# A change to a kernel

A Trainium2 kernel in Tile. Each change is traced through the code before it is run; then its result is given, and at the end why.

## The inputs

From the reference program:

~~~python
D_MODEL = 1024
BATCH = 1
SEQ = 1024
DEPTH = 2
N_A_LAYERS = DEPTH // 2
N_B_LAYERS = DEPTH - N_A_LAYERS
GLA_HEADS = 4
GLA_KEY_DIM = D_MODEL // 2
GLA_VAL_DIM = D_MODEL
GLA_HK = GLA_KEY_DIM // GLA_HEADS
GLA_HV = GLA_VAL_DIM // GLA_HEADS
GLA_GATE_RANK = 16
GLA_GATE_NORM = 16.0
GLA_CHUNK = 64
A_PROJ = 2 * GLA_KEY_DIM + 2 * GLA_VAL_DIM + GLA_GATE_RANK
SWA_HEAD_DIM = 64
SWA_Q_HEADS = D_MODEL // SWA_HEAD_DIM
SWA_GROUP = 8
SWA_KV_HEADS = SWA_Q_HEADS // SWA_GROUP
WINDOW = 128
BLOCK = 128
KV_PROJ = 2 * SWA_KV_HEADS * SWA_HEAD_DIM
REL_BUCKETS = 32
REL_MAX_DIST = 128
D_FF = 4 * D_MODEL
EPS = 1e-6
NEG = -1e30
kernel_name = "yoco_gla_swa_sink_hybrid"
_drawn_inputs = setup_inputs
def setup_inputs(seed: int = 0) -> dict:
    key = jax.random.key(seed)
    ks = jax.random.split(key, 20)
    f32 = jnp.float32
    def w(k, shape, fan_in, scale=1.0):
        return jax.random.normal(k, shape, f32) * (scale * fan_in ** -0.5)
    def gain(k, shape):
        return 1.0 + 0.02 * jax.random.normal(k, shape, f32)
    return {
        "x": jax.random.normal(ks[0], (BATCH, SEQ, D_MODEL), f32),
        "a_w_in": w(ks[1], (N_A_LAYERS, D_MODEL, A_PROJ), D_MODEL),
        "a_w_gk2": w(ks[2], (N_A_LAYERS, GLA_GATE_RANK, GLA_KEY_DIM), GLA_GATE_RANK),
        "a_b_gk": 0.1 * jax.random.normal(ks[3], (N_A_LAYERS, GLA_KEY_DIM), f32),
        "a_onorm": gain(ks[4], (N_A_LAYERS, GLA_HV)),
        "a_w_out": w(ks[5], (N_A_LAYERS, GLA_VAL_DIM, D_MODEL), GLA_VAL_DIM),
        "kv_norm": gain(ks[6], (D_MODEL,)),
        "w_kv": w(ks[7], (D_MODEL, KV_PROJ), D_MODEL),
        "b_w_q": w(ks[8], (N_B_LAYERS, D_MODEL, SWA_Q_HEADS * SWA_HEAD_DIM), D_MODEL),
        "b_sinks": 0.5 * jax.random.normal(ks[9], (N_B_LAYERS, SWA_Q_HEADS), f32),
        "b_w_out": w(ks[10], (N_B_LAYERS, SWA_Q_HEADS * SWA_HEAD_DIM, D_MODEL), D_MODEL),
        "rel_table": 0.5 * jax.random.normal(ks[11], (REL_BUCKETS, SWA_Q_HEADS), f32),
        "ln_mix": gain(ks[12], (DEPTH, D_MODEL)),
        "ln_mlp": gain(ks[13], (DEPTH, D_MODEL)),
        "w_up": w(ks[14], (DEPTH, D_MODEL, D_FF), D_MODEL),
        "w_down": w(ks[15], (DEPTH, D_FF, D_MODEL), D_FF, scale=0.5),
        "ln_final": gain(ks[16], (D_MODEL,)),
    }
def setup_inputs(seed=0):
    import zlib
    import numpy as np
    out = dict(_drawn_inputs(seed))
    spreads = {}
    factors = {'a_onorm': 5.334, 'kv_norm': 8.0, 'b_sinks': 23.581, 'ln_mlp': 3.782, 'ln_final': 8.064}
    for name, (base, spread) in spreads.items():
        noise = np.random.default_rng([zlib.crc32(name.encode()), seed]).standard_normal(out[name].shape)
        drawn = base * np.exp(spread * noise) if base else spread * noise
        out[name] = __import__('jax').numpy.asarray(drawn.astype(out[name].dtype))
    for name, factor in factors.items():
        out[name] = (out[name] * factor).astype(out[name].dtype)
    return out
~~~

## The kernel

This version passes the check below. Parts that the changes do not touch are left out, as marked.

~~~python
import math
from contextlib import ExitStack
import concourse.bass as bass
import concourse.tile as tile
from concourse import mybir
from concourse.masks import make_identity
from concourse._compat import with_exitstack
F32 = mybir.dt.float32
F32R = mybir.dt.float32r
U32 = mybir.dt.uint32
U8 = mybir.dt.uint8
AF = mybir.ActivationFunctionType
ALU = mybir.AluOpType
P = 128
D = 1024
T = 1024
NT = T // P
KD = D // P
HALF = 512
# ... lines 20 to 23 left out
FF = 4096
NF = FF // P
HEADS = 16
HD = 64
# ... lines 28 to 40 left out
def kernel_body(
    ctx: ExitStack,
    tc: tile.TileContext,
    x, a_w_in, a_w_gk2, a_b_gk, a_onorm, a_w_out, kv_norm, w_kv, b_w_q, b_sinks,
    b_w_out, rel_table, ln_mix, ln_mlp, w_up, w_down, ln_final, one_hot, out,
):
    nc = tc.nc
    const = ctx.enter_context(tc.tile_pool(name="const", bufs=1))
    raws = ctx.enter_context(tc.tile_pool(name="raws", bufs=3))
    wts = ctx.enter_context(tc.tile_pool(name="wts", bufs=12))
    acts = ctx.enter_context(tc.tile_pool(name="acts", bufs=36))
    stats = ctx.enter_context(tc.tile_pool(name="stats", bufs=24))
    dram = ctx.enter_context(tc.tile_pool(name="dram", bufs=1, space=bass.MemoryType.DRAM))
    psum = ctx.enter_context(tc.tile_pool(name="psum", bufs=2, space=bass.MemoryType.PSUM))
    def raw_block(shape, name):
        return raws.tile(shape, F32, tag="raw", name=name)
    def wt_block(shape, name):
        return wts.tile(shape, F32R, tag="wt", name=name)
    def act_block(shape, name, dt=F32):
        return acts.tile(shape, dt, tag="act", name=name)
    def stat(name, n=8):
        return stats.tile([P, n], F32, tag="stat", name=name)
    def bank(tag, name, shape=None):
        return psum.tile(shape or [P, HALF], F32, tag=tag, name=name)
# ... lines 65 to 69 left out
    def transpose(*args):
        ins = nc.tensor.transpose(*args)
        if pinned["PE"]:
            tc.keep_in_program_order(ins)
    nc.scalar.preload_act_table_set("natural_log_exp_and_others")
    ident = const.tile([P, P], F32, name="ident")
    make_identity(nc, ident)
    def split(src, shape, name, alloc, lo_eng):
        hi = alloc(shape, f"{name}_hi")
        lo = alloc(shape, f"{name}_lo")
        nc.scalar.copy(hi, src)
        lo_eng.tensor_sub(lo, src, hi.bitcast(F32))
        return hi, lo
    def mm3(ps, lhs, rhs, first, last, **kw):
        matmul(ps, lhsT=lhs[0], rhs=rhs[0], start=first, stop=False, **kw)
        matmul(ps, lhsT=lhs[0], rhs=rhs[1], start=False, stop=False, **kw)
        matmul(ps, lhsT=lhs[1], rhs=rhs[0], start=False, stop=last, **kw)
    def rstd_of(ss, n, name):
        v = stat(f"{name}_v", 1)
        r = stat(f"{name}_r", 1)
# ... lines 90 to 94 left out
        nc.vector.tensor_scalar(t, t, -0.5, 1.5, ALU.mult, ALU.add)
        nc.vector.tensor_mul(r, r, t)
        return r
    def gain_rows(vec, name):
        g = act_block([P, D], name)
        nc.sync.dma_start(g, vec.partition_broadcast(P))
# ... lines 101 to 108 stand in the diff
            return self.part(k, half, 0, HALF)
        def tok(self, k, t):
            return self.part(k, t // 4, (t % 4) * P, (t % 4 + 1) * P)
    def scaled(h, gain, name):
        hs = act_block([P, D], f"{name}_hs")
        ss = stat(f"{name}_ss", 1)
        nc.scalar.activation(hs, h, AF.Square, accum_out=ss)
        r = rstd_of(ss, D, name)
        if gain is None:
            nc.gpsimd.tensor_scalar(hs, h, r, 1.0, ALU.mult, ALU.mult)
        else:
            nc.vector.scalar_tensor_tensor(hs, h, r, gain, ALU.mult, ALU.mult)
        return hs
    def norm_tile(hn, t, h, gain, name):
# ... lines 123 to 128 stand in the diff
                k = q * 4 + j
                transpose(ps[:, j * P:(j + 1) * P], hs[:, k * P:(k + 1) * P], ident)
            pv = ps.rearrange("p (k c) -> p k c", k=4)
            for j in range(2):
                src = pv[:, 2 * j:2 * j + 2, :]
                hi = hn.hi[half][2 * q + j][:, :, c:c + P]
                nc.scalar.copy(hi, src)
                nc.vector.tensor_sub(hn.lo[half][2 * q + j][:, :, c:c + P], src, hi.bitcast(F32))
    def load_cols(w, c0, c1, name):
        raw = raw_block([P, KD, c1 - c0], f"{name}_raw")
        nc.sync.dma_start(raw, w[:, c0:c1].rearrange("(k p) c -> p k c", p=P))
        return raw
    def load_rows(w, k, name):
        raw = raw_block([P, D], f"{name}_raw")
        nc.sync.dma_start(raw, w[k * P:(k + 1) * P, :])
        return raw
    def proj_weights(w, name, k0, k1, in_acts):
        parts = []
        for k in range(k0, k1):
            alloc = (lambda s, nm: act_block(s, nm, F32R)) if k in in_acts else wt_block
            parts.append(split(load_rows(w, k, f"{name}{k}"), [P, D], f"{name}{k}", alloc,
# ... lines 150 to 153 left out
    hn = Normed("hna")
    x_in = {}
    def x_load(t, alloc):
        x_in[t] = alloc([P, D], f"x{t}")
        nc.sync.dma_start(x_in[t], xv[t * P:(t + 1) * P, :])
    x_load(0, act_block)
    g_mix0 = gain_rows(ln_mix[0], "g_mix0")
    x_load(1, act_block)
    def x_norm(t):
        norm_tile(hn, t, x_in[t], g_mix0, "na")
# ... lines 164 to 166 left out
    for t in range(2, 4):
        x_load(t, act_block)
    gla_ctx = ExitStack()
    small = gla_ctx.enter_context(tc.tile_pool(name="gla", bufs=3))
    glr_raw = raw_block([P, KD, 16], "glr_raw")
    nc.sync.dma_start(glr_raw, w_in[:, 3072:3088].rearrange("(k p) c -> p k c", p=P))
    glr_w = small.tile([P, KD, 32], F32R, name="glr_w", bufs=1)
    gk2_raw = raw_block([32, 512], "gk2_raw")
# ... lines 175 to 177 left out
    glrT = act_block([P, T], "glrT", F32R)
# ... lines 179 to 182 left out
    not_first = small.tile([P, HALF], U8, name="not_first", bufs=1)
# ... lines 184 to 190 left out
    for i in range(2):
        a = small.tile([P, P], F32, name=f"attn_sb{i}", bufs=1)
        nc.gpsimd.memset(a, 0.0)
        attn_sb.append(a)
    def glr_part(half, c0, c1):
        ps = bank("x2", f"glr_ps{half}_{c0}")[:32, 0:c1 - c0]
        for k in range(KD):
            hi, lo = hn.part(k, half, c0, c1)
            matmul(ps, lhsT=glr_w[:, k, :], rhs=hi, start=(k == 0), stop=False)
            matmul(ps, lhsT=glr_w[:, k, :], rhs=lo, start=False, stop=(k == KD - 1))
        s = slice(half * HALF + c0, half * HALF + c1)
# ... lines 202 to 206 left out
    class Head:
# ... lines 208 to 212 left out
        def decay(self, half):
            h = self.h
            s = slice(half * HALF, (half + 1) * HALF)
            t1, t2, t3 = (e[:, s] for e in self.e)
# ... lines 217 to 241 left out
    def og_split(t, tags=("x2", "x2")):
        ogT = (act_block([P, KD, P], f"ogTh{t}", F32R), act_block([P, KD, P], f"ogTl{t}", F32R))
        for q in range(2):
# ... lines 245 to 249 left out
            hi = ogT[0][:, q * 4:(q + 1) * 4, :]
# ... lines 251 to 255 left out
    def vg_weights(h):
        parts = []
        for q in range(4):
            raw = raw_block([P, 2, 512], f"wvg{h}_{q}_raw")
            rows = w_in[q * 256:(q + 1) * 256, :]
# ... lines 261 to 280 left out
    hs = {t: scaled(x_in[t], g_mix0, f"na{t}") for t in (2, 3)}
    ps_qk = []
    for half in range(2):
        ps_qk.append([bank("mm", f"q0_{half}"), bank("sc", f"k0_{half}")])
        for i in range(2):
            c0, c1 = i * 256, (i + 1) * 256
# ... lines 287 to 304 left out
    for h in range(GLA_HEADS):
# ... lines 306 to 324 left out
        for e, src in enumerate((qtv[:, :, 0, :], q_odd)):
# ... lines 326 to 345 left out
            sg = small.tile([P, 256], F32, tag="s1", name=f"sg{h}_{n}")
# ... lines 347 to 354 left out
        def inner(n, v, sg):
# ... lines 356 to 363 left out
            ah = small.tile([P, 2, P], F32R, tag="at", name=f"ah{h}_{n}", bufs=1)
            nc.scalar.copy(ah[:, 0], at)
            nc.vector.tensor_sub(ah[:, 1], at, ah[:, 0].bitcast(F32))
            v2 = (v[:, 0], v[:, 1])
            po = bank("x2", f"o{h}_{n}", [P, 256])
            mm3(po, (ah[:, 0], ah[:, 1]), v2, True, n == 0)
            if n > 0:
                ts = slice(n * P, (n + 1) * P)
                mm3(po, (qp[:, ts], ql[:, ts]), state["split"], False, True)
            if n + 1 < NT:
                pst = bank("tp", f"st{h}_{n}", [P, 256])
# ... lines 375 to 382 left out
                nc.scalar.copy(sh[:, 0], s_new)
                nc.vector.tensor_sub(sh[:, 1], s_new, sh[:, 0].bitcast(F32))
                state.update(full=s_new, split=(sh[:, 0], sh[:, 1]))
# ... lines 386 to 391 left out
        kn = [act_block([P, NT, P], f"kn{h}_{i}", F32R) for i in range(2)]
        for q in range(2):
            ps = bank("tp", f"kn{h}_{q}")
            for j in range(4):
                n = q * 4 + j
                transpose(ps[:, j * P:(j + 1) * P], kp[:, n * P:(n + 1) * P], ident)
            ks = slice(q * 4, (q + 1) * 4)
            pv = ps.rearrange("p (k c) -> p k c", k=4)
            nc.scalar.copy(kn[0][:, ks, :], pv)
            nc.vector.tensor_sub(kn[1][:, ks, :], pv, kn[0][:, ks, :].bitcast(F32))
        for n in range(1, NT):
# ... lines 403 to 405 left out
        if h == GLA_HEADS - 1:
            og_first = og_split(0, ("sc", "mm"))
        inner(NT - 1, *prev)
    gla_ctx.close()
    def proj_tile(lhs, wo, h, name, ks):
        ps = [bank(("mm", "sc")[half], f"{name}_{half}") for half in range(2)]
        k0 = ks[0][0]
        for kk in ks:
            for half in range(2):
                s = slice(half * HALF, (half + 1) * HALF)
# ... lines 416 to 418 left out
        for half in range(2):
            s = slice(half * HALF, (half + 1) * HALF)
            nc.vector.tensor_add(h[:, s], h[:, s], ps[half])
    K_ALL = (range(0, 3), range(3, KD))
    class Blocks:
        NAMES = ("b11", "b21", "b22", "t1", "t2", "t3", "t4")
        def __init__(self, name):
            self.name, self.tiles = name, {}
        def alloc(self, op, j):
            self.tiles[op, j] = [act_block([P, 2, HALF], f"{self.name}_{op}{w}{j}", F32R) for w in ("h", "l")]
        def cols(self, op, k):
            return tuple(z[:, k % 2, :] for z in self.tiles[op, k // 2])
        def first_half(self, t, hs):
            if t == 0:
# ... lines 433 to 438 stand in the diff
                for i in range(4):
                    k = q * 4 + i
                    transpose(ps[:, i * P:(i + 1) * P], hs[:, k * P:(k + 1) * P], ident)
                pv = ps.rearrange("p (k c) -> p k c", k=4)
                for j in range(2):
# ... lines 444 to 449 stand in the diff
                for op in ("b22", "t1", "t2", "t3", "t4"):
                    self.alloc(op, j)
# ... lines 452 to 481 stand in the diff
        for t in range(NT):
            if t < len(begun):
                ht = begun[t]
            else:
                ht = act_block([P, D], f"{name}h{t}")
                nc.sync.dma_start(ht, res_of(t))
            lhs = nxt
            if t + 1 < NT:
                nxt = lhs_of(t + 1)
            proj_tile(lhs, wo, ht, f"{name}{t}", K_ALL[1:] if t < len(begun) else K_ALL)
            nc.sync.dma_start(mlp.h_in[t * P:(t + 1) * P, :], ht)
# ... lines 493 to 504 stand in the diff
        PAIRS = NF // 2
        GROUPS = (3, 3, 3, 3, 2, 2)
# ... lines 507 to 525 stand in the diff
            for f in (2 * p, 2 * p + 1):
                r = self.extra([P, KD, P], f"wu{self.layer}_{f}")
# ... lines 528 to 534 stand in the diff
                st["s"] = [raw_block([P, 2, 4, P], f"s{self.layer}_{p}_{i}") for i in range(2)]
                s1, s2, s3, s4 = (z[:, i] for z in st["s"] for i in range(2))
                nc.vector.tensor_add(s1, a21, a22)
                nc.vector.tensor_sub(s2, s1, a11)
                nc.vector.tensor_sub(s3, a11, a21)
                nc.vector.tensor_sub(s4, a12, s2)
            src = {"a11": a11, "a12": a12, "a22": a22}.get(op)
# ... lines 542 to 559 stand in the diff
            self.up_c11(st)
        def up_c1(self, st):
            nc.scalar.copy(st["u"][0][:, 0:HALF], st["x"])
        def up_c11(self, st):
            c11 = st["u"][0][:, 0:HALF]
            nc.vector.tensor_add(c11, c11, st["z"])
        def up(self, p):
            ly = self.layer
            begun = p in self.pairs
# ... lines 569 to 580 stand in the diff
            nc.scalar.copy(u2[:, hi], y)
            self.up_product(x, self.up_op(p, "s2"), "t2", False, False)
            nc.scalar.copy(u1[:, hi], x)
            if not begun:
                st["z"] = bank("x2", f"uz{ly}_{p}")
                self.up_product(st["z"], self.up_op(p, "a12"), "b21", True, True)
                self.up_c11(st)
            self.up_product(x, self.up_op(p, "s3"), "t3", False, False)
            nc.vector.tensor_add(u2[:, hi], u2[:, hi], x)
            self.up_product(y, self.up_op(p, "s4"), "b22", False, True)
            nc.vector.tensor_add(u1[:, hi], u1[:, hi], y)
            self.up_product(x, self.up_op(p, "a22"), "t4", False, True)
# ... lines 593 to 646 stand in the diff
                a, b = pr.ops(prod, alloc)
                mm3(ps, (a[:, 0, s], a[:, 1, s]), (b[:, 0, :], b[:, 1, :]), first and i == 0,
                    i == len(pairs) - 1, skip_group_check=not (first and last))
        def gather(self, j, row, col, ps):
            h = self.hres[row * 4 + j][:, col * HALF:(col + 1) * HALF]
            nc.vector.tensor_add(h, h, ps)
# ... lines 653 to 662 stand in the diff
                pairs = [self.Pair(self, p) for p in range(p0, p0 + n)]
                p0 += n
                if p0 < self.PAIRS:
                    x = [bank(("mm", "sc")[j // 2], f"dx{ly}_{g}_{j}") for j in range(4)]
                    order = (("p1", x, True, (0, 0)), ("p2", z, g == 0, None), ("p6", x, False, (0, 1)),
# ... lines 668 to 680 stand in the diff
                            if to:
                                self.gather(j, *to, b)
                    continue
                before_last()
                made = [0]
                def alloc(s, nm):
                    made[0] += 1
                    return wt_block(s, nm) if made[0] <= 12 else act_block(s, nm, F32R)
                for j in range(4):
# ... lines 690 to 711 stand in the diff
        nc.sync.dma_start(oh, one_hot)
        rel = act_block([BUCKETS, HEADS], "rel")
        nc.sync.dma_start(rel, rel_table)
        ps = bank("x2", "band_ps")
        matmul(ps[:HEADS, 0:P], lhsT=rel, rhs=oh, start=True, stop=True)
# ... lines 717 to 724 stand in the diff
    gq = const.tile([P, KD, 1], F32, name="gq")
    nc.sync.dma_start(gq, ln_mix[1].rearrange("(k p o) -> p k o", p=P, o=1), allow_slow_non_contiguous=True)
    gkv = const.tile([P, KD, 1], F32, name="gkv")
# ... lines 728 to 737 stand in the diff
            mm3(ps, (w[0][:, k, :], w[1][:, k, :]), hn.cols(k, half), k == 0, k == KD - 1)
# ... lines 739 to 746 stand in the diff
        kv["v_st"] = [wt_block([P, NT, P], f"v_st{g}") for g in range(2)]
        kv["vT"] = act_block([P, T], "vT")
    def k_proj(half):
        s = slice(half * HALF, (half + 1) * HALF)
        ps = proj_T(kv["wk"], half, "mm", f"kT{half}")
        for g in range(2):
            src = ps[g * HD:(g + 1) * HD, :]
            hi, lo = kv["k_hi"][g], kv["k_lo"][g]
            for r in range(2):
                nc.scalar.copy(hi[r * HD:(r + 1) * HD, s], src)
            for r in range(2):
                nc.vector.tensor_sub(lo[r * HD:(r + 1) * HD, s], src, hi[g * HD:(g + 1) * HD, s].bitcast(F32))
    def v_proj(half):
        ps = proj_T(kv["wv"], half, "mm", f"vT{half}")
        nc.scalar.copy(kv["vT"][:, half * HALF:(half + 1) * HALF], ps)
    def v_turn(half):
        pt = bank("tp", f"vt{half}")
        for j in range(4):
            n = half * 4 + j
            transpose(pt[:, j * P:(j + 1) * P], kv["vT"][:, n * P:(n + 1) * P], ident)
        pv = pt.rearrange("p (k c) -> p k c", k=4)
        for g in range(2):
            v = kv["v_st"][g][:, half * 4:(half + 1) * 4, :]
            nc.scalar.copy(v[:, :, 0:HD], pv[:, :, g * HD:(g + 1) * HD])
            nc.vector.tensor_sub(v[:, :, HD:P], pv[:, :, g * HD:(g + 1) * HD], v[:, :, 0:HD].bitcast(F32))
    build_bias()
    hs_c = {}
# ... lines 774 to 783 stand in the diff
    turn_tile(hn, 5, hs_c[5], "nc")
# ... lines 785 to 794 stand in the diff
    def q_alloc(t):
        return [act_block([P, T], f"qs{t}_{i}", F32R) for i in range(2)]
    def q_mm(ps, w, half, ks, pin=False):
        for k in ks:
            pinned["PE"] = pin and k == ks[0]
            mm3(ps, (w[0][:, k, :], w[1][:, k, :]), hn.cols(k, half), k == 0, k == KD - 1)
        pinned["PE"] = False
    def q_out(ps, st, half):
        s = slice(half * HALF, (half + 1) * HALF)
        for i in range(2):
            own = slice(i * HD, (i + 1) * HD)
            oth = slice((1 - i) * HD, (2 - i) * HD)
            nc.scalar.copy(st[i][own, s], ps[own, :])
            nc.vector.tensor_sub(st[i][oth, s], ps[own, :], st[i][own, s].bitcast(F32))
    neg_sinks = const.tile([P, HEADS, 1], F32, name="neg_sinks")
    nc.vector.tensor_scalar(neg_sinks, sinks, -1.0, None, ALU.mult)
    UNIT = 2
    STEPS = NT * NT
# ... lines 813 to 816 left out
    def score(s, st, bias):
        t, n = divmod(s, NT)
        g = t // 4
        if s % UNIT == 0:
            u = s // UNIT
            units[u] = {"s": act_block([P, UNIT, 2, 2 * P], f"s{u}")}
            for nm in ("mx", "sm", "nm", "es"):
                units[u][nm] = stat(f"{nm}{u}", 2 * UNIT).rearrange("p (j i) -> p j i", i=2)
        un, j = unit_of(s)
        c0 = P if n == 0 else 0
        ps = bank("sc", f"sc{s}", [P, 2, 2 * P])
        keys = slice((n - 1) * P + c0, (n + 1) * P)
        for i in range(2):
            q = st[i][:, n * P:(n + 1) * P]
            matmul(ps[:, i, c0:], lhsT=q, rhs=kv["k_hi"][g][:, keys], start=True, stop=False)
            matmul(ps[:, i, c0:], lhsT=q, rhs=kv["k_lo"][g][:, keys], start=False, stop=True)
            nc.vector.tensor_tensor_reduce(
                out=un["s"][:, j, i, c0:], in0=ps[:, i, c0:], in1=bias[:, i, c0:], scale=HD ** -0.5,
                scalar=NEG, op0=ALU.add, op1=ALU.max, accum_out=un["mx"][:, j, i:i + 1])
        if j == UNIT - 1:
            ns = neg_sinks[:, 2 * t:2 * t + 2, :].rearrange("p i o -> p o i").broadcast_to([P, UNIT, 2])
            nc.vector.scalar_tensor_tensor(un["nm"], un["mx"], -1.0, ns, ALU.mult, ALU.min)
            nc.vector.tensor_sub(un["es"], un["nm"], ns)
            nc.scalar.activation(un["es"], un["es"], AF.Exp)
    def soft(s):
        un, j = unit_of(s)
        c0 = P if s % NT == 0 else 0
        for i in range(2):
            row = un["s"][:, j, i, c0:]
            nc.scalar.activation(row, row, AF.Exp, bias=un["nm"][:, j, i:i + 1], accum_out=un["sm"][:, j, i:i + 1])
# ... lines 847 to 849 left out
    def weigh(s):
        un, j = unit_of(s)
        c0 = P if s % NT == 0 else 0
        for i in range(2):
            row = un["s"][:, j, i, c0:]
            nc.gpsimd.tensor_scalar(row, row, un["sm"][:, j, i:i + 1], 1.0, ALU.mult, ALU.mult)
    def turn(s):
        un, j = unit_of(s)
        nk = 1 if s % NT == 0 else 2
        pt = bank("tp", f"pt{s}", [P, 2, 2, P])
        for c in range(nk):
            for i in range(2):
                col = P - c * P
                transpose(pt[:, c, i, :], un["s"][:, j, i, col:col + P], ident)
        pT = wt_block([P, 2, 2, 2 * P], f"pT{s}")
        src = pt[:, 0:nk].rearrange("p c i q -> p c (i q)")
        nc.scalar.copy(pT[:, 0, 0:nk], src)
        nc.vector.tensor_sub(pT[:, 1, 0:nk], src, pT[:, 0, 0:nk].bitcast(F32))
        p_tiles[s] = pT
    def value(s):
        t, n = divmod(s, NT)
# ... lines 871 to 873 left out
        po = bank("x2", f"av{s}", [P, 2 * P])
        for c in range(nk):
            for w in range(2):
                matmul(po, lhsT=kv["v_st"][g][:, n - c, :], rhs=pT[:, w, c, :],
                                 start=(c == 0 and w == 0), stop=(c == nk - 1 and w == 1))
        tmp = small.tile([HD, 2 * P], F32, tag="s1", name=f"avl{s}")
        nc.scalar.copy(tmp, po[HD:P, :])
        for i in range(2):
            nc.vector.tensor_add(oT[n][i * HD:(i + 1) * HD, t, :], po[0:HD, i * P:(i + 1) * P], tmp[:, i * P:(i + 1) * P])
    qw = {0: q_weights(0)}
    q_cur = q_alloc(0)
    for half in range(2):
        ps = bank("mm", f"qT0_{half}")
        q_mm(ps, qw[0], half, range(KD))
# ... lines 888 to 894 left out
    bias = None
# ... lines 896 to 900 left out
    def begin_out(t, k):
        if k == 0:
            ht = act_block([P, D], f"boh{t}")
            nc.sync.dma_start(ht, h_d[t * P:(t + 1) * P, :])
            begun.append(ht)
            hl = wt_block([P, 2, 3, P], f"oTa{t}")
            nc.scalar.copy(hl[:, 0], oT[t][:, 0:3, :])
            nc.gpsimd.tensor_sub(hl[:, 1], oT[t][:, 0:3, :], hl[:, 0].bitcast(F32))
            ahead[t] = hl, [bank("mm", f"boa{t}_{half}") for half in range(2)]
        hl, ps = ahead[t]
        for half in range(2):
            s = slice(half * HALF, (half + 1) * HALF)
# ... lines 913 to 915 left out
            if k == 2:
                nc.vector.tensor_add(begun[t][:, s], begun[t][:, s], ps[half])
    L_SOFT, L_WEIGH, L_TURN, L_VALUE = 2, 4, 5, 6
    for s in range(STEPS + L_VALUE):
        if s < STEPS:
# ... lines 921 to 927 stand in the diff
                k = len(wo)
                wo += proj_weights(b_w_out[0], "bwo", k, k + 1, ())
            if n == W_AT and t + 2 < NT:
                qw[t + 2] = q_weights(t + 2)
            score(s, q_cur, bias)
# ... lines 933 to 938 left out
        if s < STEPS and t + 1 < NT:
            half, q = divmod(n, 4)
            if q == 0:
                q_ps = bank("mm", f"qT{t + 1}_{half}")
# ... lines 943 to 945 left out
        f = s - (STEPS - NT)
# ... lines 947 to 950 left out
        if s < STEPS and n == NT - 1:
            q_cur = q_nxt
    swa_ctx.close()
    wo += proj_weights(b_w_out[0], "bwo", len(wo), KD, (6, 7))
    g_mlp1 = gain_rows(ln_mlp[1], "g_mlp1")
    mlp1 = Mlp(1)
    def o_split(t):
        k0 = 3 if t < AHEAD else 0
        return split(oT[t][:, k0:, :], [P, KD - k0, P], f"oTs{t}", lambda s, nm: act_block(s, nm, F32R), nc.gpsimd)
    mix_out(o_split(0), o_split, wo, lambda t: h_d[t * P:(t + 1) * P, :], g_mlp1, "bo", mlp1, begun)
    g_fin = []
    halves = [slice(0, HALF), slice(HALF, D)]
    def finish1(t):
        h = mlp1.hres[t]
        y = act_block([P, D], f"y{t}")
        ss = stat(f"fin{t}_ss", 2)
        for i, s in enumerate(halves):
            nc.scalar.activation(y[:, s], h[:, s], AF.Square, accum_out=ss[:, i:i + 1])
        for i, s in enumerate(halves):
            nc.vector.tensor_mul(y[:, s], h[:, s], g_fin[0][:, s])
        tot = stat(f"fin{t}_tot", 1)
        nc.vector.tensor_add(tot, ss[:, 0:1], ss[:, 1:2])
        r = rstd_of(tot, D, f"fin{t}")
        nc.vector.tensor_scalar(y[:, halves[0]], y[:, halves[0]], r, None, ALU.mult)
        nc.scalar.activation(y[:, halves[1]], y[:, halves[1]], AF.Copy, scale=r)
# ... lines 976 to 981 stand in the diff
def kernel(**inputs):
    import numpy as _np
    import concourse.bacc as _bacc
    import concourse.tile as _tile
    from concourse import mybir as _mybir
# ... lines 987 to 989 left out
    for name in _INS + ["one_hot"]:
        a = bucket_one_hot() if name == "one_hot" else _np.ascontiguousarray(inputs[name])
        arrays[f"in_{name}_dram"] = a
        args.append(nc.dram_tensor(f"in_{name}_dram", a.shape, _mybir.dt.from_np(a.dtype), kind="ExternalInput").ap())
    for i, (shape, dtype) in enumerate(_OUTS):
        dt = _mybir.dt.from_np(_np.dtype(dtype))
        args.append(nc.dram_tensor(f"out_{i}_dram", shape, dt, kind="ExternalOutput").ap())
# ... lines 997 to 1001 left out
~~~

## The check

Each version is built for the chip and then run in the instruction-level simulator with its race detector on. The run must end, and the outputs must be finite and agree with the reference within bounds. A version can fail by a data race, a semaphore race, a deadlock, NaN or inf, wrong values, a read of memory that it has not written, or a refusal by the build. The simulator fills memory that was never written with NaN and refuses most reads of bytes that still belong to an earlier tile. Tile gives a tile its slot at its first write; tiles of one tag take their slots in the order in which the code first writes them, while other ready work may be reordered; a deadlock over slots is found when the kernel is built.

## Change 1, to the kernel above

~~~diff
--- before.py
+++ after.py
@@ -101,8 +101,11 @@
         return g
     class Normed:
         def __init__(self, name):
-            self.hi, self.lo = ([[act_block([P, 2, HALF], f"{name}_{w}{i}_{j}", F32R) for j in range(KD // 2)]
-                                 for i in range(2)] for w in ("hi", "lo"))
+            self.name, self.hi, self.lo = name, {}, {}
+        def alloc(self, half):
+            if half not in self.hi:
+                for w, z in (("hi", self.hi), ("lo", self.lo)):
+                    z[half] = [act_block([P, 2, HALF], f"{self.name}_{w}{half}_{j}", F32R) for j in range(KD // 2)]
         def part(self, k, half, c0, c1):
             return tuple(z[half][k // 2][:, k % 2, c0:c1] for z in (self.hi, self.lo))
         def cols(self, k, half):
@@ -123,6 +126,7 @@
         turn_tile(hn, t, scaled(h, gain, f"{name}{t}"), name)
     def turn_tile(hn, t, hs, name):
         half, c = t // 4, (t % 4) * P
+        hn.alloc(half)
         for q in range(2):
             ps = bank("tp", f"{name}{t}_tp{q}")
             for j in range(4):
@@ -433,6 +437,7 @@
                 for op in ("b11", "b21"):
                     for j in range(2):
                         self.alloc(op, j)
+                self.raw = [act_block([P, 2, HALF], f"{self.name}_r{j}") for j in range(2)]
             s = slice(t * P, (t + 1) * P)
             for q, op in enumerate(("b11", "b21")):
                 ps = bank("tp", f"{self.name}{t}_tp{q}")
@@ -444,6 +449,8 @@
                     hi, lo = self.tiles[op, j]
                     src = pv[:, 2 * j:2 * j + 2, :]
                     nc.scalar.copy(hi[:, :, s], src)
+                    if q == 0:
+                        nc.scalar.copy(self.raw[j][:, :, s], src)
                     nc.vector.tensor_sub(lo[:, :, s], src, hi[:, :, s].bitcast(F32))
         def second_half(self, i, j, hs):
             if i == 0:
@@ -452,30 +459,36 @@
             c = slice(i * 256, (i + 1) * 256)
             pq = []
             for q in range(2):
-                ps = bank("tp", f"{self.name}b{i}{j}_tp{q}", [P, 2, 2, P])
+                ps = bank(("tp", "sc")[q], f"{self.name}b{i}{j}_tp{q}", [P, 2, 2, P])
                 for a in range(2):
                     k = 4 * q + 2 * j + a
                     for t in range(2):
-                        transpose(ps[:, a, t, :], hs[2 * i + t][:, k * P:(k + 1) * P], ident)
+                        transpose(ps[:, a, t, :], hs[4 + 2 * i + t][:, k * P:(k + 1) * P], ident)
                 pq.append(ps.rearrange("p a t c -> p a (t c)"))
-            p12, p22 = pq
-            hi, lo = ([self.tiles[op, j][w][:, :, c] for op in self.NAMES] for w in range(2))
-            h11, l11, h21, l21 = (z.bitcast(F32) for z in (hi[0], lo[0], hi[1], lo[1]))
-            ta = raw_block([P, 2, 2, 256], f"{self.name}ta{i}{j}")
-            tb = raw_block([P, 2, 2, 256], f"{self.name}tb{i}{j}")
-            t1, t2, t3, t4 = ta[:, 0], ta[:, 1], tb[:, 0], tb[:, 1]
-            nc.vector.tensor_sub(t1, p12, h11)
-            nc.scalar.copy(t3, p12)
-            nc.scalar.copy(hi[2], p22)
-            nc.vector.tensor_sub(t1, t1, l11)
-            nc.vector.tensor_sub(t2, p22, t1)
-            nc.vector.tensor_sub(t3, p22, t3)
-            nc.vector.tensor_sub(lo[2], p22, hi[2].bitcast(F32))
-            nc.gpsimd.tensor_sub(t4, h21, t2)
-            nc.gpsimd.tensor_add(t4, t4, l21)
-            for n, z in enumerate((t1, t2, t3, t4)):
-                nc.scalar.copy(hi[3 + n], z)
-                (nc.vector if n == 3 else nc.gpsimd).tensor_sub(lo[3 + n], z, hi[3 + n].bitcast(F32))
+            p1, p2 = pq
+            (_, h21, h22, h1, h2, h3, h4), (_, l21, l22, l1, l2, l3, l4) = (
+                [self.tiles[op, j][w][:, :, c] for op in self.NAMES] for w in range(2))
+            r11 = self.raw[j][:, :, c]
+            tmp = raw_block([P, 2, 2, 256], f"{self.name}ta{i}{j}")
+            b12, t1 = tmp[:, 0], tmp[:, 1]
+            v = nc.vector
+            nc.scalar.copy(b12, p1)
+            nc.scalar.copy(h22, p2)
+            v.tensor_sub(p1, p1, r11)
+            v.tensor_sub(l22, p2, h22.bitcast(F32))
+            v.tensor_sub(p2, p2, b12)
+            nc.scalar.copy(h3, p2)
+            nc.scalar.copy(t1, p1)
+            nc.scalar.copy(h1, p1)
+            v.tensor_sub(l3, p2, h3.bitcast(F32))
+            v.tensor_add(p2, p2, r11)
+            nc.gpsimd.tensor_sub(l1, t1, h1.bitcast(F32))
+            nc.scalar.copy(h2, p2)
+            v.tensor_sub(l2, p2, h2.bitcast(F32))
+            v.tensor_sub(p2, h21.bitcast(F32), p2)
+            v.tensor_add(p2, p2, l21.bitcast(F32))
+            nc.scalar.copy(h4, p2)
+            v.tensor_sub(l4, p2, h4.bitcast(F32))
     def mix_out(first, lhs_of, wo, res_of, gain, name, mlp, begun=()):
         nxt = first
         hs = {}
@@ -493,12 +506,13 @@
             hs[t] = scaled(ht, gain, f"{name}n{t}")
             if 0 < t <= NT // 2:
                 mlp.blocks.first_half(t - 1, hs.pop(t - 1))
-        hs = [hs[t] for t in range(NT // 2, NT)]
-        mlp.up_begin(0)
-        mlp.blocks.second_half(0, 0, hs)
+            if t == 6:
+                mlp.blocks.second_half(0, 0, hs)
+        mlp.up_begin(0, "mm")
         mlp.blocks.second_half(1, 0, hs)
-        mlp.up_begin(1)
+        mlp.up_begin(1, "mm")
         mlp.blocks.second_half(0, 1, hs)
+        mlp.up_begin(2, "x2")
         mlp.blocks.second_half(1, 1, hs)
     wo += proj_weights(a_w_out[0], "wo", 3, KD, (KD - 1,))
     class Mlp:
@@ -507,19 +521,18 @@
         def __init__(self, layer):
             self.layer = layer
             self.h_in = dram.tile([T, D], F32, name=f"hm{layer}")
-            self.u = dram.tile([FF, T], F32, name=f"u{layer}")
+            self.u_ops = dram.tile([self.PAIRS, 3, P, 2, HALF], F32, name=f"uo{layer}")
+            self.u_sums = dram.tile([self.PAIRS, 2, P, 2, HALF], F32, name=f"us{layer}")
             self.blocks = Blocks(f"hb{layer}")
             self.pairs = {}
             self.ctx = ExitStack()
             self.more = self.ctx.enter_context(tc.tile_pool(name=f"mlp{layer}", bufs=4, reuse_waits="tile"))
-        def extra(self, shape, name):
-            return self.more.tile(shape, F32, tag="more", name=name)
-        def lo_engine(self):
-            return nc.gpsimd
-        def op_split(self, src, shape, name, alloc, lo_eng):
+        def extra(self, shape, name, dt=F32):
+            return self.more.tile(shape, dt, tag="more", name=name)
+        def op_split(self, src, shape, name, alloc):
             op = alloc([P, 2] + shape, name)
             nc.scalar.copy(op[:, 0], src)
-            lo_eng.tensor_sub(op[:, 1], src, op[:, 0].bitcast(F32))
+            nc.vector.tensor_sub(op[:, 1], src, op[:, 0].bitcast(F32))
             return op
         def up_load(self, p):
             raw = []
@@ -528,7 +541,7 @@
                 nc.sync.dma_start(r, w_up[self.layer][:, f * P:(f + 1) * P].rearrange("(k p) c -> p k c", p=P))
                 raw.append(r)
             return raw
-        def up_op(self, p, op, alloc=None):
+        def up_op(self, p, op):
             st = self.pairs[p]
             (a11, a12), (a21, a22) = ((r[:, 0:4, :], r[:, 4:8, :]) for r in st["raw"])
             if op == "s1":
@@ -542,18 +555,17 @@
             if src is None:
                 n = int(op[1]) - 1
                 src = st["s"][n // 2][:, n % 2]
-            return self.op_split(src, [4, P], f"{op}_{self.layer}_{p}", alloc or wt_block, nc.gpsimd)
+            return self.op_split(src, [4, P], f"{op}_{self.layer}_{p}", wt_block)
         def up_product(self, ps, a, op, first, last):
             for k in range(4):
                 mm3(ps, (a[:, 0, k, :], a[:, 1, k, :]), self.blocks.cols(op, k), first and k == 0, k == 3,
                     skip_group_check=not (first and last))
-        def up_begin(self, p):
+        def up_begin(self, p, tag):
             ly = self.layer
             st = self.pairs[p] = {"raw": self.up_load(p)}
-            alloc = lambda s, nm: act_block(s, nm, F32R)
-            ops = [self.up_op(p, op, alloc) for op in ("a11", "a12")]
-            st["x"], st["z"] = bank("mm", f"ux{ly}_{p}"), bank("x2", f"uz{ly}_{p}")
-            st["u"] = [act_block([P, T], f"u{ly}_{p}_{i}") for i in range(2)]
+            ops = [self.up_op(p, op) for op in ("a11", "a12")]
+            st["x"], st["z"] = bank(tag, f"ux{ly}_{p}"), bank("x2", f"uz{ly}_{p}")
+            st["u"] = [act_block([P, T], f"u{ly}_{p}_0")]
             self.up_product(st["x"], ops[0], "b11", True, False)
             self.up_c1(st)
             self.up_product(st["z"], ops[1], "b21", True, True)
@@ -569,12 +581,13 @@
             if not begun:
                 st = self.pairs[p] = {"raw": self.up_load(p)}
                 a11 = self.up_op(p, "a11")
-                st["u"] = [act_block([P, T], f"u{ly}_{p}_{i}") for i in range(2)]
+                st["u"] = [act_block([P, T], f"u{ly}_{p}_0")]
                 st["x"] = bank("mm", f"ux{ly}_{p}")
                 self.up_product(st["x"], a11, "b11", True, False)
                 self.up_c1(st)
             st = self.pairs[p]
             lo, hi = slice(0, HALF), slice(HALF, T)
+            st["u"].append(act_block([P, T], f"u{ly}_{p}_1"))
             u1, u2 = st["u"]
             x, y = st["x"], bank("sc", f"uy{ly}_{p}")
             self.up_product(y, self.up_op(p, "s1"), "t1", True, False)
@@ -593,54 +606,62 @@
             nc.scalar.activation(u2[:, lo], x, AF.Relu)
             nc.vector.tensor_scalar(u2[:, hi], u2[:, hi], 0.0, None, ALU.max)
             nc.vector.tensor_scalar(u1, u1, 0.0, None, ALU.max)
-            for i, u in enumerate((u1, u2)):
+            for u in (u1, u2):
                 nc.scalar.activation(u, u, AF.Square)
-                f = 2 * p + i
-                nc.sync.dma_start(self.u[f * P:(f + 1) * P, :], u)
+            a11, a21, a12, a22 = (u[:, z] for u in (u1, u2) for z in (lo, hi))
+            for i, src in enumerate((a11, a12, a22)):
+                op = self.op_split(src, [HALF], f"uo{ly}_{p}_{i}", lambda s, nm: act_block(s, nm, F32R))
+                nc.sync.dma_start(self.u_ops[p, i], op.bitcast(F32))
+            sums = [act_block([P, 2, HALF], f"us{ly}_{p}_{i}") for i in range(2)]
+            s1, s2, s3, s4 = (z[:, i] for z in sums for i in range(2))
+            nc.vector.tensor_add(s1, a21, a22)
+            nc.vector.tensor_sub(s2, s1, a11)
+            nc.sync.dma_start(self.u_sums[p, 0], sums[0])
+            nc.vector.tensor_sub(s3, a11, a21)
+            nc.vector.tensor_sub(s4, a12, s2)
+            nc.sync.dma_start(self.u_sums[p, 1], sums[1])
             del self.pairs[p]
         PRODUCTS = {"p1": ("a11", "b11"), "p2": ("a12", "b21"), "p3": ("s4", "b22"), "p4": ("a22", "t4"),
                     "p5": ("s1", "t1"), "p6": ("s2", "t2"), "p7": ("s3", "t3")}
         class Pair:
             def __init__(self, mlp, p):
-                ly = mlp.layer
-                self.mlp, self.p, self.made = mlp, p, {}
-                self.n = 0
-                lo, hi = slice(0, HALF), slice(HALF, T)
-                u, w = [], []
-                for f in (2 * p, 2 * p + 1):
-                    r = act_block([P, T], f"du{ly}_{f}")
-                    nc.sync.dma_start(r, mlp.u[f * P:(f + 1) * P, :])
-                    u.append(r)
-                for f in (2 * p, 2 * p + 1):
-                    r = act_block([P, D], f"dw{ly}_{f}")
-                    nc.sync.dma_start(r, w_down[ly][f * P:(f + 1) * P, :])
-                    w.append(r)
-                self.src = {"a11": u[0][:, lo], "a21": u[0][:, hi], "a12": u[1][:, lo], "a22": u[1][:, hi],
-                            "b11": w[0][:, lo], "b12": w[0][:, hi], "b21": w[1][:, lo], "b22": w[1][:, hi]}
+                self.mlp, self.p, self.src, self.made = mlp, p, {}, {}
+            def sums_of_u(self, i):
+                r = act_block([P, 2, HALF], f"ds{self.mlp.layer}_{self.p}_{i}")
+                nc.sync.dma_start(r, self.mlp.u_sums[self.p, i])
+                for k in range(2):
+                    self.src[f"s{2 * i + k + 1}"] = r[:, k]
+            def rows(self, i):
+                ly, f = self.mlp.layer, 2 * self.p + i
+                r = act_block([P, D], f"dw{ly}_{f}")
+                nc.sync.dma_start(r, w_down[ly][f * P:(f + 1) * P, :])
+                self.src[f"b{i + 1}1"], self.src[f"b{i + 1}2"] = r[:, 0:HALF], r[:, HALF:D]
             def sums(self):
-                z, ly, p = self.src, self.mlp.layer, self.p
-                s = raw_block([P, 2, HALF], f"ds{ly}_{p}")
-                t = self.mlp.extra([P, 2, HALF], f"dt{ly}_{p}")
-                z["s1"], z["s2"], z["t1"], z["t2"] = s[:, 0], s[:, 1], t[:, 0], t[:, 1]
-                z["s3"], z["s4"], z["t3"], z["t4"] = z["a21"], z["a12"], z["b12"], z["b21"]
+                z = self.src
+                t = self.mlp.extra([P, 2, HALF], f"dt{self.mlp.layer}_{self.p}")
+                z["t1"], z["t2"], z["t3"], z["t4"] = t[:, 0], t[:, 1], z["b12"], z["b21"]
                 v = nc.vector
-                v.tensor_add(z["s1"], z["a21"], z["a22"])
                 v.tensor_sub(z["t1"], z["b12"], z["b11"])
-                v.tensor_sub(z["s2"], z["s1"], z["a11"])
                 v.tensor_sub(z["t2"], z["b22"], z["t1"])
-                v.tensor_sub(z["s3"], z["a11"], z["a21"])
                 v.tensor_sub(z["t3"], z["b22"], z["b12"])
-                v.tensor_sub(z["s4"], z["a12"], z["s2"])
                 v.tensor_sub(z["t4"], z["b21"], z["t2"])
+            def op(self, op, alloc):
+                if op not in self.made:
+                    name = f"d{op}_{self.mlp.layer}_{self.p}"
+                    if op[0] == "a":
+                        self.made[op] = r = act_block([P, 2, HALF], name, F32R)
+                        nc.sync.dma_start(r.bitcast(F32), self.mlp.u_ops[self.p, ("a11", "a12", "a22").index(op)])
+                    else:
+                        if op in ("b11", "b21"):
+                            self.rows(int(op[1]) - 1)
+                        elif op[0] == "s" and op not in self.src:
+                            self.sums_of_u((int(op[1]) - 1) // 2)
+                        elif op == "t2":
+                            self.sums()
+                        self.made[op] = self.mlp.op_split(self.src[op], [HALF], name, alloc)
+                return self.made[op]
             def ops(self, prod, alloc):
-                if prod not in self.made:
-                    out = []
-                    for op in self.mlp.PRODUCTS[prod]:
-                        self.n += 1
-                        eng = nc.vector if self.n % 7 == 0 else nc.gpsimd
-                        out.append(self.mlp.op_split(self.src[op], [HALF], f"d{op}_{self.mlp.layer}_{self.p}", alloc, eng))
-                    self.made[prod] = out
-                return self.made[prod]
+                return [self.op(op, alloc) for op in self.mlp.PRODUCTS[prod]]
         def down_product(self, ps, pairs, prod, j, alloc, first, last):
             s = slice(j * P, (j + 1) * P)
             for i, pr in enumerate(pairs):
@@ -653,10 +674,6 @@
         def down(self, finish, before_last):
             ly = self.layer
             self.hres = []
-            for t in range(NT):
-                h = act_block([P, D], f"hr{ly}_{t}")
-                nc.sync.dma_start(h, self.h_in[t * P:(t + 1) * P, :])
-                self.hres.append(h)
             z = [bank(("tp", "x2")[j // 2], f"dz{ly}_{j}") for j in range(4)]
             p0 = 0
             for g, n in enumerate(self.GROUPS):
@@ -668,13 +685,15 @@
                              ("p7", x, False, (1, 1)), ("p4", x, False, (1, 0)), ("p5", None, True, (1, 1)),
                              ("p3", None, False, (0, 1)))
                     for prod, banks, first, to in order:
-                        if prod == "p6":
-                            for pr in pairs:
-                                pr.sums()
                         if prod == "p5":
                             x = [bank(("mm", "sc")[j // 2], f"dy{ly}_{g}_{j}") for j in range(4)]
                         for pr in pairs:
                             pr.ops(prod, wt_block)
+                        if g == 0 and prod in ("p1", "p2"):
+                            for t in range(len(self.hres), len(self.hres) + 4):
+                                h = act_block([P, D], f"hr{ly}_{t}")
+                                nc.sync.dma_start(h, self.h_in[t * P:(t + 1) * P, :])
+                                self.hres.append(h)
                         for j in range(4):
                             b = (banks or x)[j]
                             self.down_product(b, pairs, prod, j, wt_block, first, prod in ("p4", "p3"))
@@ -690,22 +709,18 @@
                     x = bank("mm", f"ex{ly}_{j}")
                     y = bank("sc", f"ey{ly}_{j}")
                     for prod, b, first, to in (("p1", x, True, (0, 0)), ("p2", z[j], False, (0, 0)),
-                                               ("p5", y, True, (1, 1)), ("p6", x, False, (0, 1)), ("p3", y, False, (0, 1)),
+                                               ("p6", x, False, (0, 1)), ("p5", y, True, (1, 1)), ("p3", y, False, (0, 1)),
                                                ("p7", x, False, (1, 1)), ("p4", x, False, (1, 0))):
-                        if prod == "p5" and j == 0:
-                            for pr in pairs:
-                                pr.sums()
                         self.down_product(b, pairs, prod, j, alloc, first, prod in ("p2", "p4", "p3"))
                         self.gather(j, *to, b)
                         if prod == "p3":
                             finish(j)
                     finish(4 + j)
-            self.ctx.close()
         def run(self, finish, before_last):
             for p in range(self.PAIRS):
                 self.up(p)
             self.down(finish, before_last)
-    bias_d = dram.tile([HEADS, P, 2 * P], F32, name="bias_d")
+    band_d = dram.tile([HEADS, 3 * P], F32, name="band_d")
     h_d = dram.tile([T, D], F32, name="h_d")
     def build_bias():
         oh = act_block([BUCKETS, P], "oh")
@@ -717,8 +732,7 @@
         band = act_block([HEADS, 3 * P], "band")
         nc.vector.memset(band, 8.0 * NEG)
         nc.vector.tensor_scalar(band[:, P:2 * P], ps[:HEADS, 0:P], 8.0, None, ALU.mult)
-        for i in range(P):
-            nc.sync.dma_start(bias_d[:, i, :], band[:, P - 1 - i:3 * P - 1 - i])
+        nc.sync.dma_start(band_d, band)
     g_mlp0 = gain_rows(ln_mlp[0], "g_mlp0")
     mlp = Mlp(0)
     mix_out(og_first, og_split, wo, lambda t: xv[t * P:(t + 1) * P, :], g_mlp0, "op", mlp)
@@ -728,10 +742,10 @@
     nc.sync.dma_start(gkv, kv_norm.rearrange("(k p o) -> p k o", p=P, o=1), allow_slow_non_contiguous=True)
     sinks = const.tile([P, HEADS, 1], F32, name="sinks")
     nc.sync.dma_start(sinks, b_sinks[0].rearrange("(h o) -> h o", o=1).partition_broadcast(P))
-    def gained(w, c0, c1, g, name):
+    def gained(w, c0, c1, g, name, alloc=wt_block):
         raw = load_cols(w, c0, c1, name)
         nc.vector.tensor_mul(raw, raw, g.broadcast_to([P, KD, c1 - c0]))
-        return split(raw, [P, KD, c1 - c0], name, wt_block, nc.gpsimd)
+        return split(raw, [P, KD, c1 - c0], name, alloc, nc.gpsimd)
     def proj_T(w, half, tag, name):
         ps = bank(tag, name)
         for k in range(KD):
@@ -739,8 +753,8 @@
         return ps
     kv = {}
     def kv_weights():
-        kv["wk"] = gained(w_kv, 0, P, gkv, "wkk")
-        kv["wv"] = gained(w_kv, P, 2 * P, gkv, "wkv")
+        for i, w in enumerate(("wk", "wv")):
+            kv[w] = gained(w_kv, i * P, (i + 1) * P, gkv, f"kv{w}", lambda s, nm: mlp.extra(s, nm, F32R))
     def kv_tiles():
         kv["k_hi"] = [wt_block([P, T], f"k_hi{g}") for g in range(2)]
         kv["k_lo"] = [wt_block([P, T], f"k_lo{g}") for g in range(2)]
@@ -774,10 +788,12 @@
     def finish0(t):
         nc.sync.dma_start(h_d[t * P:(t + 1) * P, :], mlp.hres[t])
         hs_c[t] = scaled(mlp.hres[t], None, f"nc{t}")
+        if 2 < t < 4:
+            for i in range(t):
+                turn_tile(hn, i, hs_c[i], "nc")
+    hn = Normed("hnc")
     mlp.run(finish0, kv_weights)
-    hn = Normed("hnc")
-    for t in range(NT // 2):
-        turn_tile(hn, t, hs_c[t], "nc")
+    turn_tile(hn, 3, hs_c[3], "nc")
     kv_tiles()
     k_proj(0)
     turn_tile(hn, 4, hs_c[4], "nc")
@@ -785,10 +801,11 @@
     v_proj(0)
     turn_tile(hn, 6, hs_c[6], "nc")
     turn_tile(hn, 7, hs_c[7], "nc")
+    k_proj(1)
+    v_proj(1)
+    mlp.ctx.close()
     swa_ctx = ExitStack()
     small = swa_ctx.enter_context(tc.tile_pool(name="swa", bufs=4, reuse_waits="tile"))
-    k_proj(1)
-    v_proj(1)
     oT = [act_block([P, KD, P], f"oT{t}") for t in range(NT)]
     def q_weights(t):
         return gained(b_w_q[0], t * P, (t + 1) * P, gq, f"wbq{t}")
@@ -921,7 +938,9 @@
             t, n = divmod(s, NT)
             if n == 0:
                 bias = small.tile([P, 2, 2 * P], F32, tag="bias", name=f"bias{t}", bufs=2)
-                nc.sync.dma_start(bias, bias_d[2 * t:2 * t + 2].rearrange("h i j -> i h j"))
+                rows = bass.AP(tensor=band_d.tensor, offset=band_d.offset + 2 * t * 3 * P + P - 1,
+                               ap=[[-1, P], [3 * P, 2], [1, 2 * P]])
+                nc.sync.dma_start(bias, rows)
                 if t + 1 < NT:
                     q_nxt = q_alloc(t + 1)
             if s >= STEPS - 14 and n in (2, 4) or s == STEPS - 6:
@@ -976,6 +995,7 @@
         for s in halves:
             nc.sync.dma_start(out[0, t * P:(t + 1) * P, s], y[:, s])
     mlp1.run(finish1, lambda: g_fin.append(gain_rows(ln_final, "g_fin")))
+    mlp1.ctx.close()
 _INS = ["x", "a_w_in", "a_w_gk2", "a_b_gk", "a_onorm", "a_w_out", "kv_norm", "w_kv", "b_w_q", "b_sinks",
         "b_w_out", "rel_table", "ln_mix", "ln_mlp", "w_up", "w_down", "ln_final"]
 _OUTS = [((1, 1024, 1024), "float32")]
~~~

### Trace

1. The hunks, in order.
   - `Normed` allocates its "act" tiles lazily per half; `turn_tile` calls `hn.alloc(half)`.
   - `first_half` adds two "act" tiles `self.raw`.
   - `second_half` works in place in two PSUM banks ("tp", "sc"), with one "raw" tile instead of two.
   - `mix_out` calls `second_half(0, 0)` at t == 6 and adds `up_begin(2, "x2")`.
   - `Mlp.__init__` replaces DRAM `u` by `u_ops` and `u_sums`; `extra` takes a dtype; the pool "more" keeps `bufs=4`. `op_split` uses VectorE.
   - `up_begin` takes its operands from "wt"; the second `u` tile is appended in `up`.
   - `up` stores three split operands and two tiles of sums per pair.
   - `Pair` makes operands on demand; `sums` takes one "more" tile.
   - `down` loads `hres` in group 0 at p1 and p2, and the last group puts p6 before p5.
   - The bias goes through `band_d` and a hand-built DRAM pattern.
   - `kv_weights` allocates from `mlp.extra`; both `ctx.close()` calls move later.
   - `hn` is created before the run, and `finish0(3)` turns tiles 0 to 2.

2. Is the algebra of `second_half` intact? p1 = b12 and p2 = b22. After `v.tensor_sub(p1, p1, r11)`, p1 = b12 - b11 = t1. After `v.tensor_sub(p2, p2, b12)`, p2 = b22 - b12 = t3. Adding r11 gives b22 - b12 + b11 = b22 - t1 = t2. Then h21 - t2 + l21 = t4. All four equal the old values up to rounding.

3. Are its operands legal? Each VectorE instruction has one PSUM input and the other in SBUF, and PSUM writes are fp32. The only GpSimd operation, `tensor_sub(l1, t1, h1...)`, reads the SBUF copy `t1`. The Trainium skill's PSUM page bars GpSimd from PSUM and allows VectorE only one PSUM tensor input. Both rules hold. ScalarE and VectorE alternate on one bank, but Tile orders same-bank accesses.

4. Who writes `self.raw[j]`? `first_half` for t = 0 to 3 copies columns t*128 to t*128+127 when q == 0, which covers 512 columns. `second_half` reads c = 0:256 or 256:512. `first_half(3)` runs at t == 4, before t == 6. At t == 6 the dictionary holds 4, 5 and 6; i = 0 reads hs[4] and hs[5]. After the loop, i = 1 reads hs[6] and hs[7]. All keys exist.

5. Do three begun pairs fit in "more"? `up_load` makes two tiles per pair: r0 holding a11, a12 and r1 holding a21, a22. Pairs 0 and 1 fill four slots. r0 of pair 2 needs r0 of pair 0 released. The remaining readers of that tile are the s2 to s4 operations in `up_op(0, "s1")`; they write "raw" tiles before any "wt" split. They can therefore be issued ahead of pair 2's "wt" tiles. r0 of pair 2 then lands, and its a11 and a12 need nothing from r1. r1 of pair 2 can wait for a22 of pair 0. No cycle follows here.

6. PSUM in the three starts: x0 and x1 take both "mm" banks. z0 and z1 in "x2" are freed by `up_c11`, so x2 and z2 can use that tag. `up(3)` asks for "mm" and "x2" banks after earlier pairs release theirs. This count closes.

7. Are the stored u operands consistent? `u1` yields a11 (lo) and a21 (hi), `u2` yields a12 and a22, as the old `src` did. `u_ops[p, i]` has order a11, a12, a22, matching `.index(op)`. The sums are stored as (s1, s2) and (s3, s4), and `sums_of_u` uses index 0 for s1, s2 and index 1 for s3, s4. The last-trip slices have shape [P, 2, HALF] at p = 15, within `PAIRS` = 16.

8. In `Pair.sums`, t3 overwrites b12 and t4 overwrites b21. b11 was split at p1 and b21 at p2, before p6 reaches t2. b22 is split later at p3 and is not overwritten. a22 comes from DRAM. In the last group p6 now precedes p5, so t1 exists when p5 asks for it. Nothing is lost.

9. Bias pattern: the offset is 2t*384 + 127, with steps [-1, 384, 1]. Partition i, head h and column j read band[2t+h, 127 - i + j]. The old row i was `band[:, P-1-i:3P-1-i]`, the same elements. At i = 0, j = 255 the column is 382, below 384. At i = 127, j = 0 it is 0.

10. "more" in the last group of layer 0: how many tiles must live together? `GROUPS` = (3, 3, 3, 3, 2, 2), so the last group holds pairs 14 and 15. Before its products, `before_last()` runs `kv_weights`. For "wk" and "wv", `split` calls `alloc` twice, for hi and lo, through `mlp.extra(s, nm, F32R)`. That is four tiles of tag "more". The pool has `bufs=4`.

11. When are those four released? `proj_T` reads wk in `k_proj(0)` and `k_proj(1)`, and wv in `v_proj(0)` and `v_proj(1)`. All stand after `mlp.run`. `k_proj(1)` and `v_proj(1)` read the second half of `hn`, turned from hs_c[4] to hs_c[7], which come from `finish(4 + j)` in the last group.

12. Does the last group need another "more" tile? Product p6 is ("s2", "t2"). For "t2", `Pair.op` calls `self.sums()`, which executes `t = self.mlp.extra([P, 2, HALF], ...)`. At j = 0, pair 14 asks for a fifth tile and pair 15 for a sixth. These pairs are new, so `made` is empty and nothing was prepared beforehand.

13. Could the order of first writes save it? The kv tiles are written first in code, so same-tag order gives them their slots before pair 14's sums. A kv slot frees only after `k_proj(1)` or `v_proj(1)`. Those need the finished h rows. The rows need p6 gathered into them, and p6 needs t2 in the unavailable slot. The cycle is closed. Moving `mlp.ctx.close()` after `v_proj(1)` adds no slot.

14. Previously the kv weights lived in "wt", and "more" then served only the sums at that point. Layer 1's `before_last` makes only `g_fin`, so the cycle is confined to layer 0.

15. Weighing: algebra, DRAM indices, bias reads and three begun pairs close. The slot cycle of steps 10 to 13 depends on no timing and should be met while slots are assigned at the build, before any value is computed. The forecast is a deadlock over "more" slots.

Verdict before the run: it deadlocks (chance of passing: 4 in 100).

### Result

The version deadlocked.

~~~text
DeadlockException: Deadlock detected!
Tile wbq3_raw_10173 (needed by I-10174, InstDMACopy from kernel.py::143) is waiting for a slot of tag 'raw' of pool 'raws' (bufs=3); all of that tag's slots are held by wbq0_raw_9777, wbq1_raw_9862, wbq2_raw_9908.
Tile dt0_14_9107 (needed by I-9108, InstTensorTensor from kernel.py::644) is waiting for a slot of tag 'more' of pool 'mlp0' (bufs=4); all of that tag's slots are held by kvwk_hi_9047, kvwk_lo_9048, kvwv_hi_9054, kvwv_lo_9055.
Tile ex0_2_9320 (needed by I-9322, InstMatmult from kernel.py::67) is waiting for a slot of tag 'mm' of pool 'psum' (bufs=2); all of that tag's slots are held by ex0_0_9058, ex0_1_9241.
If the tiles on a line above must be live at the same time, raise bufs= for their tag or give some of them another tag.
  line 1017, in kernel: with _tile.TileContext(nc, schedule_with_timeline_sim=True) as tc:
~~~

## Trying a fix

Steps 10 to 13 found this fault: dt0_14 lacks a "more" slot behind kvwk_hi, kvwk_lo, kvwv_hi and kvwv_lo; the wbq3_raw and ex0_2 waits follow. The repair gives `Pair.sums` a "raw" slot, since "raws" holds nothing permanently there and the kv tiles keep "more".

~~~diff
--- before.py
+++ after.py
@@ -639,5 +639,5 @@
             def sums(self):
                 z = self.src
-                t = self.mlp.extra([P, 2, HALF], f"dt{self.mlp.layer}_{self.p}")
+                t = raw_block([P, 2, HALF], f"dt{self.mlp.layer}_{self.p}")
                 z["t1"], z["t2"], z["t3"], z["t4"] = t[:, 0], t[:, 1], z["b12"], z["b21"]
                 v = nc.vector
~~~

A group needs at most three sums tiles, each freed once t2 and t1 are split, and "raws" has three slots of the same 4 KiB. The kv raw tiles precede them and free at their splits, so no wait points forward. No pool grows. The last group puts 12 operands in "wt" and 10 in "act", beside 8 rows; that seems to fit. The residual risk is a later fault hidden by the deadlock, in `hn` or at the pool close. Chance of passing: 82 in 100.

The patched version was refused by the build.

~~~text
ValueError: I-9870: neuron-cc cannot compile the DMA traced at kernel.py:943. Its source access pattern on band_d_3640 is [[-1, 128], [384, 2], [1, 256]] ([step, count] in elements, after Bass reshaped it to match the other side), starting at element 127. Dim 0 has a step of -1, and only a later dim may step backwards through DRAM. Issue one DMA for each step of dim 0, or copy in forward order and reorder afterwards (a matmul with a flipped identity reverses the partitions of finite values).
  line 1019, in kernel: r = _run(nc, [arrays], core_ids=[0])
~~~

### A second try, on top of the first

The slot deadlock is gone from the message; a refusal that it hid now shows. I-9870 is the bias load at t = 0: its source on band_d is [[-1, 128], [384, 2], [1, 256]] from element 127. The offset `P - 1` and the step `[-1, P]` in `rows` make it, because partition i needs `band` from column 127 - i, and partitions must be dim 0. Step 9 checked the elements, not this rule. A repair needs a dim 0 that steps forward while the partitions stay outermost in SBUF. One copy within DRAM can supply it: with heads outermost, the source is [[384, 16], [-1, 128], [1, 256]], so only a later dim steps backwards. The eight loads then read `bias_d` forward. Splitting each load by partition would need 1024 DMAs. No other printed pattern steps backwards.

~~~diff
--- before.py
+++ after.py
@@ -722,4 +722,5 @@
             self.down(finish, before_last)
     band_d = dram.tile([HEADS, 3 * P], F32, name="band_d")
+    bias_d = dram.tile([HEADS, P, 2 * P], F32, name="bias_d")
     h_d = dram.tile([T, D], F32, name="h_d")
     def build_bias():
@@ -734,4 +735,7 @@
         nc.vector.tensor_scalar(band[:, P:2 * P], ps[:HEADS, 0:P], 8.0, None, ALU.mult)
         nc.sync.dma_start(band_d, band)
+        rows = bass.AP(tensor=band_d.tensor, offset=band_d.offset + P - 1,
+                       ap=[[3 * P, HEADS], [-1, P], [1, 2 * P]])
+        nc.sync.dma_start(bias_d, rows)
     g_mlp0 = gain_rows(ln_mlp[0], "g_mlp0")
     mlp = Mlp(0)
@@ -939,7 +943,5 @@
             if n == 0:
                 bias = small.tile([P, 2, 2 * P], F32, tag="bias", name=f"bias{t}", bufs=2)
-                rows = bass.AP(tensor=band_d.tensor, offset=band_d.offset + 2 * t * 3 * P + P - 1,
-                               ap=[[-1, P], [3 * P, 2], [1, 2 * P]])
-                nc.sync.dma_start(bias, rows)
+                nc.sync.dma_start(bias, bias_d[2 * t:2 * t + 2].rearrange("h i j -> i h j"))
                 if t + 1 < NT:
                     q_nxt = q_alloc(t + 1)
~~~

Head h, row i, column j reads element 384h + 127 - i + j, which stays within columns 0 to 382 of its row, so the values equal the old `bias_d`. The refusal itself permits a backward later dim. The load line is the one that passed before. The risks are how the dependency tracking and the reshaping treat the negative step; the single writer of `band_d` overlaps every read of it. A further hidden fault in values or races remains possible. Chance of passing: 79 in 100.

The patched version passed the check.

The passing run confirms both patches together, in the build and the simulator; the patched version was not run on a chip. The patch cures both faults. It gives up loading the bias straight from `band_d`, at the cost of a DRAM table, and up to three sums tiles now share "raws". Giving the kv weights another tag is another place to mend. The first forecast's "10 in "act"" omits six operands loaded from `u_ops`: "act" gets 16.

## Why change 1 failed

The deciding rule, in the check's text, is that a tile gets its slot at its first write, in code order within a tag. Before the change the kv weights used "wt", so "more" was free for the sums.

The second fault has its own rule, in the build's refusal: dim 0 of this DMA's source may not step backwards through DRAM, while a later dim may. The old kernel met it because each row of `bias_d` was stored by its own DMA from a shifted slice of `band`, and the loads stepped forward.

On a chip. The build stops while the instructions are being ordered, so no program exists and nothing reaches a chip.

The trace in hindsight. Steps 10 to 13 decided the deadlock, and its message names the holders that they predicted.

Step 9 recounts the indices correctly but leaves out whether the build accepts the pattern. The deadlock, found earlier in the build, hid that refusal. Step 15 counts the bias reads among the parts that close, and the refusal shows that they did not.

The patched version keeps the three begun pairs, the in-place `second_half` and the stored u operands. Its pass shows that these parts build and give values within the check's bounds in the simulator. It replaces step 9's pattern by a copy of the same elements, whose values passed.

To carry over. When tiles that outlive a phase are moved to another tag, count them against that tag's `bufs` together with the tiles of that tag that the phase itself must have live at the same time. Then check whether their release depends on that phase. For a hand-built DMA pattern, check the step of dim 0 against the build's rules as well as the elements it reaches.
